# A change to a kernel

A Trainium2 kernel in Tile for eight cores. Each change is traced through the code before it is run; then its result is given, and at the end why.

## The inputs

From the reference program:

~~~python
D_MODEL = 1024
BATCH = 1
SEQ = 512
DEPTH = 1
CONV_GROUPS = 8
ATTN_HEADS = 8
HEAD_DIM = D_MODEL // (CONV_GROUPS + ATTN_HEADS)
CONV_WIDTH = CONV_GROUPS * HEAD_DIM
ATTN_WIDTH = ATTN_HEADS * HEAD_DIM
MIX_WIDTH = CONV_WIDTH + ATTN_WIDTH
IN_WIDTH = 3 * CONV_WIDTH + 3 * ATTN_WIDTH
CONV_K = 3
MOBA_BLOCK = 256
MOBA_TOPK = 3
ATTN_Q_CHUNK = 64
PEER_HEADS = 8
PEER_NKEYS = 128
PEER_N_EXPERTS = PEER_NKEYS * PEER_NKEYS
PEER_DKEY = 256
PEER_TOPK = 16
PEER_TOKEN_CHUNK = 128
NORM_EPS = 1e-6
NEG_INF = -1e30
kernel_name = "hybrid_conv_moba_peer_block"
_drawn_inputs = setup_float32
def setup_float32(seed: int = 0) -> dict:
    key = jax.random.key(0)
    ks = jax.random.split(key, 16)
    D = D_MODEL
    def nrm(k, shape, scale):
        return jax.random.normal(k, shape, jnp.float32) * scale
    return {
        "x": nrm(ks[0], (BATCH, SEQ, D), 1.0),
        "c": nrm(ks[1], (BATCH, D), 1.0),
        "ada_w": nrm(ks[2], (DEPTH, D, 6 * D), 0.5 * D ** -0.5),
        "ada_b": nrm(ks[3], (DEPTH, 6 * D), 0.02),
        "mix_pre_gain": 1.0 + nrm(ks[4], (DEPTH, D), 0.02),
        "mix_post_gain": 1.0 + nrm(ks[5], (DEPTH, D), 0.02),
        "w_in": nrm(ks[6], (DEPTH, D, IN_WIDTH), D ** -0.5),
        "conv_w": nrm(ks[7], (DEPTH, CONV_K, CONV_WIDTH), CONV_K ** -0.5),
        "group_gain": 1.0 + nrm(ks[8], (DEPTH, MIX_WIDTH), 0.02),
        "w_out": nrm(ks[9], (DEPTH, MIX_WIDTH, D), MIX_WIDTH ** -0.5),
        "ffn_pre_gain": 1.0 + nrm(ks[10], (DEPTH, D), 0.02),
        "ffn_post_gain": 1.0 + nrm(ks[11], (DEPTH, D), 0.02),
        "peer_wq": nrm(ks[12], (DEPTH, D, PEER_HEADS * PEER_DKEY), D ** -0.5),
        "peer_keys": nrm(ks[13], (DEPTH, PEER_HEADS, 2, PEER_NKEYS, PEER_DKEY // 2), (PEER_DKEY // 2) ** -0.5),
        "peer_u": nrm(ks[14], (DEPTH, PEER_N_EXPERTS, D), D ** -0.5),
        "peer_v": nrm(ks[15], (DEPTH, PEER_N_EXPERTS, D), D ** -0.5),
    }
def setup_float32(seed=0):
    import zlib
    import numpy as np
    out = dict(_drawn_inputs(seed))
    spreads = {}
    factors = {}
    for name, (base, spread) in spreads.items():
        noise = np.random.default_rng([zlib.crc32(name.encode()), seed]).standard_normal(out[name].shape)
        drawn = base * np.exp(spread * noise) if base else spread * noise
        out[name] = __import__('jax').numpy.asarray(drawn.astype(out[name].dtype))
    for name, factor in factors.items():
        out[name] = (out[name] * factor).astype(out[name].dtype)
    return out
def setup_inputs():
    return {k: jnp.asarray(v).astype(jnp.bfloat16) for k, v in setup_float32(0).items()}
~~~

## The kernel

This version passes the check below.

~~~python
import numpy as np
import ml_dtypes
from concourse import mybir
import concourse.bass as bass
FP = mybir.dt.float32
BF = mybir.dt.bfloat16
FR = mybir.dt.float32r
U32 = mybir.dt.uint32
AF = mybir.ActivationFunctionType
ALU = mybir.AluOpType
AX = mybir.AxisListType
GRP = [list(range(8))]
EPS = 1e-6
ALL = ("core_a", "core_b", "hbm")
def input_shard_spec():
    return {
        "x": (None, ALL, None),
        "peer_wq": (None, None, ALL),
        "peer_keys": (None, ALL, None, None, None),
        "peer_u": (None, ALL, None),
        "peer_v": (None, ALL, None),
    }
def _consts():
    p = np.arange(128)
    ident = np.eye(128)
    mask = np.where(p[None, :] <= p[:, None], 0.0, -1e30)
    blk = (p[:, None] // 64 == p[None, :] // 64).astype(np.float64)
    selb = np.zeros((128, 4, 64))
    for b in range(4):
        for m in range(64):
            j, bb = m // 4, m % 4
            if bb == b:
                selb[np.arange(8) * 16 + j, b, m] = 1.0
    same = (p[:, None] // 4 == p[None, :] // 4).astype(np.float64)
    return np.concatenate([ident, mask, blk, same, selb.reshape(128, 256)], axis=1).astype(ml_dtypes.bfloat16)
def kernel(tc, ins, outs):
    nc = tc.nc
    V, S, T, P, D = nc.vector, nc.scalar, nc.tensor, nc.gpsimd, nc.sync
    pid = nc.partition_id()
    PE, ACT, DVE = mybir.EngineType.PE, mybir.EngineType.Activation, mybir.EngineType.DVE
    def cc(stream, out, in_, **kw):
        with tc.collective(replica_groups=GRP, shared_outs=[out], sems=1, stream=stream) as c:
            (recv,) = c.sems
            inc = c.remote_dma_broadcast_einops(out, in_, remote_sem=recv, **kw)
            c.wait_inc(recv, inc, acquire=[out])
    def cc_many(stream, sends):
        with tc.collective(
            replica_groups=GRP, shared_outs=[o for o, _, _ in sends], sems=len(sends), stream=stream
        ) as c:
            inc = [
                c.remote_dma_broadcast_einops(o, i, remote_sem=r, **kw) for (o, i, kw), r in zip(sends, c.sems)
            ]
            for (o, _, _), r, n in zip(sends, c.sems, inc):
                c.wait_inc(r, n, acquire=[o])
    def gate(dma, on):
        tc.add_manual_dep(
            dma.ins, on.ins.name,
            mybir.DependencyInfo(mybir.DependencyClass.Sync, mybir.DependencyReason.DATA), reason="load order",
        )
    psp = tc.psum_pool(name="psum", bufs=6)
    ps = psp.__enter__()
    def bank(shape, dt=FP):
        return ps.tile(shape, dt, name="bank", tag="b")
    def ubank(shape, dt=FP):
        return ps.tile(shape, dt, name="ubank", tag="u", bufs=2)
    keepc = tc.sbuf_pool(name="keep", bufs=1)
    kp = keepc.__enter__()
    cst = kp.tile([128, 3 * 128 + 256], BF, name="cst")
    ident = kp.tile([128, 128], BF, name="ident")
    mask = cst[:, 0:128]
    selb = cst[:, 384:640].rearrange("p (b m) -> p b m", b=4)
    identf = kp.tile([128, 128], FP, name="identf")
    blk = cst[:, 128:256]
    ones = kp.tile([128, 128], BF, name="ones")
    samef = kp.tile([128, 128], FP, name="samef")
    io = kp.tile([128, 128, 16], BF, name="io")
    sel = kp.tile([128, 16], BF, name="sel")
    uv = [kp.tile([128, 2, 1024], BF, name=f"u{i}", tag=f"uv{i}") for i in range(8)]
    uT = kp.tile([128, 8, 2048], BF, name="uT", tag="uT")
    wqr = kp.tile([128, 8, 256], FR, name="wqr")
    kT = kp.tile([128, 2, 128], FR, name="kT")
    x1n = kp.tile([64, 4, 256], FP, name="x1n")
    gp2n = kp.tile([64, 256], FP, name="gp2n")
    x1 = kp.tile([128, 8, 64], FP, name="x1")
    h2b = [kp.tile([128, 4, 64], BF, name=f"h2b{h}") for h in range(2)]
    h2l = [kp.tile([128, 4, 64], BF, name=f"h2l{h}") for h in range(2)]
    h2bg = [kp.tile([128, 8, 4, 64], BF, name=f"h2bg{h}") for h in range(2)]
    h2lg = [kp.tile([128, 8, 4, 64], BF, name=f"h2lg{h}") for h in range(2)]
    gp2 = kp.tile([128, 8], FP, name="gp2")
    g2x = kp.tile([128, 2, 16, 4], FP, name="g2x")
    x1x = kp.tile([128, 2, 64, 4], FP, name="x1x")
    epsb = kp.tile([128, 1], FP, name="epsb")
    ctab = nc.inline_tensor(_consts(), name="ctab")
    mixc = tc.sbuf_pool(name="mix", bufs=1)
    mx = mixc.__enter__()
    ms = tc.manual_schedule(engines={PE, ACT, DVE, mybir.EngineType.SP, mybir.EngineType.Pool})
    ms.__enter__()
    vc = mx.tile([8, 128], BF, name="vc")
    va = mx.tile([56, 128], BF, name="va")
    vb = mx.tile([64, 128], BF, name="vb")
    rows = lambda ap: ap.rearrange("(a b) -> a b", b=128)
    xo = mx.tile([64, 1024], BF, name="xo")
    S.dma_start(out=vc[:], in_=rows(ins["c"][0]))
    S.dma_start(out=xo[:], in_=ins["x"][0])
    S.dma_start(out=ident[:], in_=ctab[:, 0:128])
    S.dma_start(out=va[0:8, :], in_=rows(ins["mix_pre_gain"][0]))
    S.dma_start(out=va[8:56, :], in_=rows(ins["ada_b"][0]))
    S.preload_act_table_set("natural_log_exp_and_others")
    V.memset(vb[:], 0.0)
    V.memset(epsb[:], EPS)
    V.memset(ones[:], 1.0)
    wadav = ins["ada_w"][0].rearrange("(k p) n -> p k n", p=128)
    wa = [mx.tile([128, 4, 256], BF, name=f"wa{h}") for h in range(2)]
    for h in range(2):
        D.dma_start(out=wa[h][:], in_=wadav[:, 4 * h : 4 * h + 4, bass.ds(pid * 256, 256)])
    wi = mx.tile([128, 8, 6, 64], BF, name="wi")
    winv = ins["w_in"][0].rearrange("(k p) (s r n) -> p k s r n", p=128, s=6, r=8)
    def wload(slot, sec):
        return D.dma_start(
            out=wi[:, :, slot, :], in_=winv[:, :, sec, bass.ds(pid, 1), :].rearrange("p k o n -> p k (o n)")
        )
    for slot, sec in ((1, 3), (3, 4), (0, 1), (2, 2)):
        wload(slot, sec)
    bulk = []
    def load(out, in_, on=None):
        d = D.dma_start(out=out, in_=in_)
        if len(bulk) > 2:
            gate(d, bulk[-3])
        if on is not None:
            gate(d, on)
        bulk.append(d)
    uview = ins["peer_u"][0].rearrange("(i p) d -> p i d", p=128)
    vview = ins["peer_v"][0].rearrange("(i p) d -> p i d", p=128)
    wb = mx.tile([128, 8, 512], BF, name="wb")
    wo = mx.tile([128, 8, 1024], BF, name="wo")
    wov = ins["w_out"][0].rearrange("(h r p) d -> h p r d", h=2, r=8)
    wq = mx.tile([128, 8, 256], BF, name="wq")
    keys = mx.tile([128, 2, 128], BF, name="keys")
    P.dma_start(out=vb[0:8, :], in_=rows(ins["mix_post_gain"][0]))
    P.dma_start(out=vb[8:16, :], in_=rows(ins["ffn_pre_gain"][0]))
    P.dma_start(out=vb[16:24, :], in_=rows(ins["ffn_post_gain"][0]))
    gg2 = ins["group_gain"][0].rearrange("(h r p) -> h r p", h=2, r=8)
    for h in range(2):
        P.dma_start(out=vb[24:32, h * 64 : (h + 1) * 64], in_=gg2[h])
    P.dma_start(out=vb[32:56, 0:64], in_=ins["conv_w"][0].rearrange("k (r p) -> (k r) p", r=8))
    P.iota(io[:], pattern=[[1, 128], [0, 16]], base=0, channel_multiplier=0, allow_small_or_imprecise_dtypes=True)
    P.tensor_copy(sel[:], ident[:, bass.ds(pid * 16, 16)])
    ups = {}
    def ut_t(i, bk):
        ups[i] = bk([128, 8, 128], BF)
        for k in range(8):
            T.transpose(ups[i][:, k, :], uv[i // 2][:, i % 2, k * 128 : (k + 1) * 128], ident[:])
    def ut_e(i, h, f):
        f(uT[:, h * 4 : h * 4 + 4, i * 128 : (i + 1) * 128], ups[i][:, h * 4 : h * 4 + 4, :])
    def ut(i, engs):
        ut_t(i, ubank)
        for h in range(2):
            ut_e(i, h, V.tensor_copy if engs[h] == "v" else S.copy)
    def warm(n, bk=ubank):
        wp = bk([128, 128])
        for _ in range(n):
            T.matmul(wp[:], ident[:], ident[:], start=True, stop=True)
    ss = mx.tile([64, 1], FP, name="ss")
    rs = mx.tile([64, 1], FP, name="rs")
    junk = mx.tile([64, 1024], BF, name="junk")
    xn = mx.tile([64, 1024], BF, name="xn")
    V.scalar_tensor_tensor(junk[:], xo[:], 1.0, xo[:], op0=ALU.mult, op1=ALU.mult, accum_out=ss[:])
    cps0 = ubank([128, 8], BF)
    T.transpose(cps0[:], vc[:], ident[0:8, 0:8])
    sg = mx.tile([128, 8], FP, name="sg")
    S.activation(sg[:], cps0[:], AF.Exp, scale=-1.0)
    S.activation(rs[:], ss[:], AF.Ln, scale=1.0 / 1024, bias=epsb[0:64])
    S.activation(rs[:], rs[:], AF.Exp, scale=-0.5)
    V.tensor_scalar_add(sg[:], sg[:], 1.0)
    V.reciprocal(sg[:], sg[:])
    V.tensor_mul(sg[:], cps0[:], sg[:])
    sc = mx.tile([128, 8, 2], BF, name="sc")
    V.tensor_copy(sc[:, :, 0], sg[:])
    V.tensor_sub(sc[:, :, 1], sg[:], sc[:, :, 0])
    V.tensor_scalar_mul(xn[:], xo[:], rs[:])
    def matvec(w, nb, name):
        mps = ubank([128, nb, 2])
        for i in range(nb):
            for k in range(8):
                T.matmul(mps[:, i, :], w(k)[:, i * 128 : (i + 1) * 128], sc[:, k, :], start=(k == 0), stop=(k == 7))
        mown = mx.tile([128, nb], FP, name=name)
        return mown, V.tensor_reduce(mown[:], mps[:], axis=AX.X, op=ALU.add)
    warm(19)
    m1o, m1i = matvec(lambda k: wa[k // 4][:, k % 4], 2, "m1o")
    xnT = [bank([128, 4, 64], BF) for _ in range(2)]
    for k in range(8):
        T.transpose(xnT[k // 4][:, k % 4, :], xn[:, k * 128 : (k + 1) * 128], ident[0:64, 0:64])
    xTo = [mx.tile([128, 4, 64], BF, name=f"xTo{h}") for h in range(2)]
    hT = [mx.tile([128, 8, 4, 64], BF, name=f"hT{h}") for h in range(2)]
    V.tensor_copy(xTo[0][:], xnT[0][:])
    S.copy(xTo[1][:], xnT[1][:])
    V.tensor_copy(identf[:], ident[:])
    mod1 = mx.tile([128, 16], FP, name="mod1")
    mod2 = mx.tile([128, 32], FP, name="mod2")
    cc_many(
        "m",
        [(mod1[:].rearrange("p (r i) -> p r i", r=8), m1o[:], dict(repeat="R p i -> S p R i"))]
        + [
            (
                hT[h][:].rearrange("p r k m -> p r (k m)"), xTo[h][:].rearrange("p k m -> p (k m)"),
                dict(repeat="R p f -> S p R f"),
            )
            for h in range(2)
        ],
    )
    vps = ubank([128, 56], BF)
    T.transpose(vps[:], va[:], ident[0:56, 0:56])
    vT = mx.tile([128, 56], FP, name="vT")
    V.tensor_copy(vT[:], vps[:])
    warm(24, bank)
    vps2 = ubank([128, 64], BF)
    T.transpose(vps2[:], vb[:], ident[0:64, 0:64])
    vT2 = mx.tile([128, 64], FP, name="vT2")
    ggo = mx.tile([128, 1], FP, name="ggo")
    dcw = mx.tile([64, 3, 64], FR, name="dcw")
    cwo = mx.tile([64, 3], FP, name="cwo")
    a1 = mx.tile([128, 8], FP, name="a1")
    shb = mx.tile([128, 8], BF, name="shb")
    bia = mx.tile([128, 3], FP, name="bia")
    bq = mx.tile([128, 1], FP, name="bq")
    wis = [mx.tile([128, 4, 64], BF, name=f"wis{k}") for k in range(8)]
    wit = [mx.tile([128, 2, 64], BF, name=f"wit{k}") for k in range(8)]
    V.tensor_add(mod1[:, 8:16], mod1[:, 8:16], vT[:, 16:24])
    a1i = V.scalar_tensor_tensor(a1[:], mod1[:, 8:16], 1.0, vT[:, 0:8], op0=ALU.add, op1=ALU.mult)
    V.tensor_add(shb[:], mod1[:, 0:8], vT[:, 8:16])
    bps = ubank([128, 3])
    def bias(m):
        for k in range(8):
            T.matmul(
                bps[:, m : m + 1], wi[:, k, 2 * m : 2 * m + 2, :].rearrange("p a n -> p (a n)"), shb[:, k : k + 1],
                start=(k == 0), stop=(k == 7),
            )
    for m in range(2):
        bias(m)
    for k in range(8):
        if k in (3, 6):
            S.activation(wis[k][:], wi[:, k, 0:4, :], AF.Copy, scale=a1[:, k : k + 1])
        else:
            V.tensor_scalar_mul(wis[k][:], wi[:, k, 0:4, :], a1[:, k : k + 1])
    V.tensor_copy(bia[:, 0:2], bps[:, 0:2])
    V.tensor_scalar_mul(bq[:], bia[:, 0:1], 0.125)
    v2i = V.tensor_copy(vT2[:], vps2[:])
    for k in range(3):
        P.tensor_copy(cwo[:, k : k + 1], vT2[0:64, bass.ds(pid + 32 + k * 8, 1)])
    P.tensor_copy(ggo[:], vT2[:, bass.ds(pid + 24, 1)])
    pt = [bank([128, 512]) for _ in range(3)]
    def proj(m, k):
        return T.matmul(
            pt[m][:].rearrange("p (r n) -> p r n", r=8),
            (wis[k][:, 2 * m : 2 * m + 2] if m < 2 else wit[k][:]).rearrange("p a n -> p (a n)"), hT[k // 4][:, :, k % 4, :], start=(k == 0), stop=(k == 7),
        )
    for h in range(2):
        for m in (1, 0):
            for k in range(4 * h, 4 * h + 4):
                proj(m, k)
    for slot, sec in ((5, 5), (4, 0)):
        gate(wload(slot, sec), a1i)
    load(cst[:], ctab[:, 128:768], on=a1i)
    load(keys[:], ins["peer_keys"][0, 0].rearrange("s n k -> n s k"))
    load(wq[:], ins["peer_wq"][0].rearrange("(k p) n -> p k n", p=128))
    for h in range(2):
        load(wb[:, :, h * 256 : (h + 1) * 256], wadav[:, :, bass.ds(pid * 512 + (2048 + h * 256), 256)])
    for g in range(2):
        for h in range(2):
            load(wo[h * 64 : (h + 1) * 64, g * 4 : g * 4 + 4, :], wov[h, :, g * 4 : g * 4 + 4, :])
    qs = [mx.tile([128, 128 * (3 - 2 * h)], BF, name=f"qs{h}") for h in range(2)]
    gcs = mx.tile([64, 512], FP, name="gcs")
    gbs = mx.tile([64, 512], FP, name="gbs")
    ks = mx.tile([128, 512], BF, name="ks")
    vs = mx.tile([128, 4, 64], BF, name="vs")
    def wscale(k, e):
        e.tensor_scalar(wit[k][:], wi[:, k, 4:6, :], a1[:, k : k + 1], None, op0=ALU.mult)
    V.tensor_scalar_add(ks[64:128, :], pt[1][64:128, :], bia[64:128, 1:2])
    for k in (0, 5, 1, 6, 2, 7, 3, 4):
        wscale(k, V if k < 5 else P)
    S.activation(qs[1][64:128, :], pt[0][64:128, 384:512], AF.Identity, scale=0.125, bias=bq[64:128])
    S.activation(qs[0][64:128, :], pt[0][64:128, 0:384], AF.Identity, scale=0.125, bias=bq[64:128])
    S.activation(gcs[:], pt[0][0:64, :], AF.Identity, bias=bia[0:64, 0:1])
    for k in range(3):
        P.tensor_scalar(dcw[:, k, :], ident[0:64, 0:64], cwo[:, k : k + 1], None, op0=ALU.mult)
    P.tensor_copy(samef[:], cst[:, 256:384])
    e64 = mx.tile([128, 64], FP, name="e64")
    P.memset(e64[:], 64.0 * EPS)
    epsc = mx.tile([128, 1], FP, name="epsc")
    P.memset(epsc[:], 0.0)
    P.memset(epsc[0:64, :], EPS)
    dz = mx.tile([128, 4, 128], BF, name="dz")
    P.memset(dz[:], 0.0)
    P.tensor_copy(wqr[:], wq[:])
    sps_ = {}
    def smask(i):
        sps_[i] = (bank if i else ubank)([128, 512])
        T.matmul(sps_[i][:, i * 128 : (i + 1) * 128], ident[:], mask, start=True, stop=False)
    def score(i):
        n = (i + 1) * 128
        qi = qs[1][64:128, :] if i == 3 else qs[0][64:128, i * 128 : n]
        if i:
            T.matmul(sps_[i][:, 0 : i * 128], qi, ks[64:128, 0 : i * 128], start=False, stop=False)
        T.matmul(sps_[i][:, i * 128 : n], qi, ks[64:128, i * 128 : n], start=False, stop=True)
    for i in (3, 2, 1, 0):
        smask(i)
    proj(2, 0)
    for i in (3, 2, 1, 0):
        score(i)
    bias(2)
    for k in range(1, 8):
        proj(2, k)
    vT_ = mx.tile([128, 512], BF, name="vT_")
    vp = ubank([128, 4, 64], BF)
    def vtr():
        for t in range(4):
            T.transpose(vp[:, t, :], vT_[64:128, t * 128 : (t + 1) * 128], ident[64:128, 64:128])
    u = mx.tile([64, 514], FR, name="uconv")
    V.memset(u[:, 0:2].bitcast(FP), 0.0)
    nbs, zs, pes, pts, yps = {}, {}, {}, {}, {}
    def smax(i):
        n = (i + 1) * 128
        nb = mx.tile([128, 1], FP, name=f"nb{i}")
        V.tensor_reduce(nb[:], sps_[i][:, 0:n], axis=AX.X, op=ALU.max, negate=True)
        nbs[i] = nb
    def sexp(i):
        n = (i + 1) * 128
        pe = mx.tile([128, 512], BF, name=f"pe{i}")
        z = mx.tile([128, 1], FP, name=f"z{i}")
        S.activation(pe[:, 0:n], sps_[i][:, 0:n], AF.Exp, bias=nbs[i][:], accum_out=z[:])
        zs[i] = z
        pes[i] = pe
    def sdz(i):
        P.tensor_scalar(dz[:, i, 64:128], e64[:], zs[i][:], zs[i][:], op0=ALU.mult, op1=ALU.mult)
    ptp = {}
    def spt(i):
        pp = bank([128, 512], BF)
        for b in range(i + 1):
            T.transpose(pp[:, b * 128 : (b + 1) * 128], pes[i][:, b * 128 : (b + 1) * 128], ident[:])
        ptp[i] = pp
    def sptc(i, eng):
        n = (i + 1) * 128
        pt_ = mx.tile([128, 512], BF, name=f"pts{i}")
        (S.copy if eng == "s" else V.tensor_copy)(pt_[:, 0:n], ptp[i][:, 0:n])
        pts[i] = pt_
    def spv(i):
        h, o = i // 2, i % 2 * 128
        if h not in yps:
            yps[h] = bank([128, 256])
        for b in range(i + 1):
            T.matmul(
                yps[h][64:128, o : o + 128], vs[:, b, :], pts[i][:, b * 128 : (b + 1) * 128], start=(b == 0), stop=(b == i)
            )
    sq = mx.tile([128, 512], BF, name="sq")
    rg = mx.tile([128, 512], FP, name="rgn")
    yn = mx.tile([128, 512], BF, name="yn")
    gps_ = {}
    def yconv(h):
        c = slice(h * 256, (h + 1) * 256)
        V.tensor_mul(yps[h][0:64, :], cps[0:64, c], gbs[:, c])
    def gnorm_a(h):
        S.activation(sq[:, h * 256 : (h + 1) * 256], yps[h][:], AF.Square)
    def gnorm_z(h):
        gp = bank([128, 256])
        for j in range(2):
            T.matmul(gp[:, j * 128 : (j + 1) * 128], dz[:, 2 * h + j, :], ident[:], start=j == 0, stop=False)
        gps_[h] = gp
    def gnorm_m(h):
        T.matmul(gps_[h][:], blk, sq[:, h * 256 : (h + 1) * 256], start=False, stop=True)
    def gnorm_r(h):
        c = slice(h * 256, (h + 1) * 256)
        S.activation(rg[:, c], gps_[h][:], AF.Ln, scale=1.0 / 64, bias=epsc[:])
        S.activation(rg[:, c], rg[:, c], AF.Exp, scale=-0.5)
    def gnorm_y(h):
        c = slice(h * 256, (h + 1) * 256)
        return V.scalar_tensor_tensor(yn[:, c], yps[h][:], ggo[:], rg[:, c], op0=ALU.mult, op1=ALU.mult)
    def conv():
        cps = bank([128, 512])
        for k in range(3):
            T.matmul(cps[0:64, :], dcw[:, k, :], u[:, k : k + 512], start=(k == 0), stop=(k == 2))
        return cps
    smax(3)
    sexp(3)
    smax(2)
    sexp(2)
    smax(1)
    smax(0)
    V.scalar_tensor_tensor(u[:, 2:514], pt[1][0:64, :], bia[0:64, 1:2], gcs[:], op0=ALU.add, op1=ALU.mult)
    V.tensor_copy(bia[:, 2:3], bps[:, 2:3])
    spt(3)
    sexp(1)
    sptc(3, "v")
    S.activation(vT_[64:128, :], pt[2][64:128, :], AF.Identity, bias=bia[64:128, 2:3])
    cps = conv()
    vtr()
    spt(2)
    spt(1)
    V.tensor_copy(vs[:], vp[:])
    sexp(0)
    sptc(2, "v")
    S.activation(gbs[:], pt[2][0:64, :], AF.Identity, bias=bia[0:64, 2:3])
    spt(0)
    sptc(1, "v")
    sptc(0, "s")
    for i in (3, 2, 1, 0):
        sdz(i)
    spv(3)
    spv(2)
    yconv(1)
    spv(1)
    spv(0)
    yconv(0)
    m2o, _ = matvec(lambda k: wb[:, k], 4, "m2o")
    gnorm_z(1)
    gnorm_z(0)
    gnorm_a(1)
    gnorm_m(1)
    gnorm_a(0)
    gnorm_r(1)
    gnorm_m(0)
    gnorm_y(1)
    gnorm_r(0)
    yni = gnorm_y(0)
    yr = mx.tile([128, 8, 64], BF, name="yr")
    cc_many(
        "y",
        [
            (mod2[:].rearrange("p (r i) -> p r i", r=8), m2o[:], dict(repeat="R p i -> S p R i")),
            (yr[:], yn[:], dict(rearrange="R p (S f) -> S p R f")),
        ],
    )
    for i in range(4):
        load(uv[i][:], uview[:, 2 * i : 2 * i + 2, :], on=yni if i == 0 else None)
    kps = ubank([128, 2, 128], BF)
    for s in range(2):
        T.transpose(kps[:, s, :], keys[:, s, :], ident[:])
    xop = bank([128, 8, 64], BF)
    for k in range(8):
        T.transpose(xop[:, k, :], xo[:, k * 128 : (k + 1) * 128], ident[0:64, 0:64])
    warm(42)
    V.tensor_copy(kT[:], kps[:])
    S.copy(x1[:], xop[:])
    V.tensor_add(mod2[:], mod2[:], vT[:, 24:56])
    g1, sh2, sc2, g2 = (mod2[:, s * 8 : s * 8 + 8] for s in range(4))
    gp1 = mx.tile([128, 8], FP, name="gp1")
    V.tensor_mul(gp1[:], g1, vT2[:, 0:8])
    a2 = mx.tile([128, 8], FP, name="a2")
    V.scalar_tensor_tensor(a2[:], sc2, 1.0, vT2[:, 8:16], op0=ALU.add, op1=ALU.mult)
    V.tensor_mul(gp2[:], g2, vT2[:, 16:24])
    H = [slice(0, 4), slice(4, 8)]
    ops = [bank([128, 4, 64]) for _ in range(2)]
    s2 = [[mx.tile([128, 4, 64], BF, name=f"sqc{n}{h}") for h in range(2)] for n in range(2)]
    rr = [mx.tile([128, 64], FP, name=f"rc{n}") for n in range(2)]
    bc = lambda a, h: a[:, H[h]].unsqueeze(2).to_broadcast([128, 4, 64])
    rb = lambda r: r[:, None, :].to_broadcast([128, 4, 64])
    t1 = mx.tile([128, 8, 64], FP, name="t1")
    t2 = mx.tile([128, 8, 64], FP, name="t2")
    t3 = mx.tile([128, 8, 64], FP, name="t3")
    for h in range(2):
        for k in range(4):
            for r in range(8):
                kk = h * 4 + k
                T.matmul(ops[h][:, k, :], wo[:, r, kk * 128 : (kk + 1) * 128], yr[:, r, :], start=(r == 0), stop=(r == 7))
        S.activation(s2[0][h][:], ops[h][:], AF.Square)
        V.tensor_tensor(t1[:, H[h]], ops[h][:], bc(gp1, h), op=ALU.mult)
    sp1 = bank([128, 64])
    for k in range(8):
        T.matmul(sp1[:], ones[:], s2[0][k // 4][:, k % 4, :], start=(k == 0), stop=(k == 7))
    S.activation(rr[0][:], sp1[:], AF.Ln, scale=1.0 / 1024, bias=epsb[:])
    S.activation(rr[0][:], rr[0][:], AF.Exp, scale=-0.5)
    for i in range(3):
        ut_t(i, ubank if i < 2 else bank)
    ut_e(0, 0, S.copy)
    sp2 = bank([128, 64])
    for e, c in ((V, slice(0, 5)), (P, slice(5, 8))):
        e.tensor_tensor(
            t1[:, c], t1[:, c], rr[0][:, None, :].to_broadcast([128, c.stop - c.start, 64]), op=ALU.mult
        )
    for h in range(2):
        V.tensor_tensor(x1[:, H[h]], x1[:, H[h]], t1[:, H[h]], op=ALU.add)
        S.activation(s2[1][h][:], x1[:, H[h]], AF.Square)
        for k in range(4):
            T.matmul(sp2[:], ones[:], s2[1][h][:, k, :], start=(h == 0 and k == 0), stop=(h == 1 and k == 3))
    for h in range(2):
        V.tensor_tensor(t2[:, H[h]], x1[:, H[h]], bc(a2, h), op=ALU.mult)
    for h in range(2):
        ut_e(1, h, V.tensor_copy)
    S.activation(rr[1][:], sp2[:], AF.Ln, scale=1.0 / 1024, bias=epsb[:])
    S.activation(rr[1][:], rr[1][:], AF.Exp, scale=-0.5)
    for i in range(3, 8):
        ut_t(i, bank)
    ut_e(0, 1, S.copy)
    for i in range(2, 6):
        for h in range(2):
            ut_e(i, h, S.copy)
    for h in range(2):
        V.tensor_tensor(t2[:, H[h]], t2[:, H[h]], rb(rr[1]), op=ALU.mult)
        V.tensor_tensor(h2b[h][:], t2[:, H[h]], bc(sh2, h), op=ALU.add)
    for h in range(2):
        V.tensor_tensor(t3[:, H[h]], t2[:, H[h]], bc(sh2, h), op=ALU.add)
        V.tensor_tensor(h2l[h][:], t3[:, H[h]], h2b[h][:], op=ALU.subtract)
    for i in range(6, 8):
        for h in range(2):
            ut_e(i, h, V.tensor_copy)
    cc_many(
        "b",
        [
            (
                dst[h][:].rearrange("p r k m -> p r (k m)"), src[h][:].rearrange("p k m -> p (k m)"),
                dict(repeat="R p f -> S p R f"),
            )
            for dst, src in ((h2bg, h2b), (h2lg, h2l))
            for h in range(2)
        ],
    )
    mixc.__exit__(None, None, None)
    ffnc = tc.sbuf_pool(name="ffn", bufs=1, reuse_waits="tile")
    fx = ffnc.__enter__()
    vw = [kp.tile([128, 2, 1024], BF, name=f"vw{i}", tag=f"uv{i}") for i in range(8)]
    def vload(i, on=None):
        load(vw[i][:], vview[:, 2 * i : 2 * i + 2, :], on=on)
    ge = [fx.tile([128, n, 512], BF, name=f"ge{n}") for n in (12, 4)]
    abk = {}
    def amat_k(i, h):
        if h == 0:
            abk[i] = bank([128, 512])
        for k in range(4 * h, 4 * h + 4):
            T.matmul(
                abk[i][:].rearrange("p (r m) -> p r m", r=8), uT[:, k, i * 128 : (i + 1) * 128], h2bg[h][:, :, k % 4, :],
                start=(k == 0), stop=(k == 7),
            )
    def gelu(i):
        S.activation(ge[i // 12][:, i % 12, :], abk[i][:], AF.Gelu_apprx_tanh)
    def amat(i):
        amat_k(i, 0)
        amat_k(i, 1)
        gelu(i)
    h2p = [fx.tile([128, 512], FR, name=f"h2p{k}") for k in range(8)]
    qT = [fx.tile([128, 512], FR, name=f"qT{s}") for s in range(2)]
    def repack(k, eng):
        h = k // 4
        return eng.tensor_tensor(
            h2p[k][:].rearrange("p (r m) -> p r m", r=8), h2bg[h][:, :, k % 4, :], h2lg[h][:, :, k % 4, :], op=ALU.add
        )
    qps = []
    def qproj(k):
        if k == 0:
            qps.extend(bank([128, 512]) for _ in range(2))
        for s in range(2):
            T.matmul(qps[s][:], wqr[:, k, s * 128 : (s + 1) * 128], h2p[k][:], start=(k == 0), stop=(k == 6))
    def qevac():
        for s, f in ((0, S.copy), (1, V.tensor_copy)):
            f(
                qT[s][:].rearrange("p (q r j) -> p q r j", q=4, r=8),
                qps[s][:].rearrange("p (r q j) -> p q r j", r=8, q=4),
            )
    v1 = fx.tile([128, 4, 2, 16], FP, name="v1")
    i16 = fx.tile([128, 4, 2, 16], U32, name="i16")
    cand = fx.tile([128, 4, 80], FP, name="cand")
    t16 = fx.tile([128, 4, 16], FP, name="t16")
    p16 = fx.tile([128, 4, 16], U32, name="p16")
    spb = {}
    def scores(q):
        spb[q] = bank([128, 256])
        for s in range(2):
            T.matmul(
                spb[q][:, s * 128 : (s + 1) * 128], qT[s][:, q * 128 : (q + 1) * 128], kT[:, s, :], start=True, stop=True
            )
    def topk(h):
        tmp = fx.tile([128, 4, 128], FP, name="tmp")
        tmc = fx.tile([128, 2, 80], FP, name="tmc")
        sides = [(2 * h + j, s, spb[2 * h + j][:, s * 128 : (s + 1) * 128]) for j in range(2) for s in range(2)]
        for j in range(2):
            for n, (q, s, src) in list(enumerate(sides))[2 * j : 2 * j + 2]:
                V.max(v1[:, q, s, 0:8], src)
            for n, (q, s, src) in list(enumerate(sides))[2 * j : 2 * j + 2]:
                V.match_replace(tmp[:, n], v1[:, q, s, 0:8], src, -3e38)
            for n, (q, s, src) in list(enumerate(sides))[2 * j : 2 * j + 2]:
                V.max(v1[:, q, s, 8:16], tmp[:, n])
            for n, (q, s, src) in list(enumerate(sides))[2 * j : 2 * j + 2]:
                V.max_index(i16[:, q, s, 0:8], v1[:, q, s, 0:8], src)
                V.max_index(i16[:, q, s, 8:16], v1[:, q, s, 8:16], tmp[:, n])
        qq = (2 * h, 2 * h + 1)
        for q in qq:
            a, b = v1[:, q, 0, :], v1[:, q, 1, :]
            V.tensor_tensor(
                cand[:, q, 0:64].rearrange("p (i j) -> p i j", i=8),
                a[:, 0:8].unsqueeze(2).to_broadcast([128, 8, 8]), b[:, None, 0:8].to_broadcast([128, 8, 8]), op=ALU.add,
            )
            V.tensor_scalar_add(cand[:, q, 64:72], b[:, 8:16], a[:, 0:1])
            V.tensor_scalar_add(cand[:, q, 72:80], a[:, 8:16], b[:, 0:1])
        for q in qq:
            V.max(t16[:, q, 0:8], cand[:, q, :])
        for q in qq:
            V.match_replace(tmc[:, q % 2], t16[:, q, 0:8], cand[:, q, :], -3e38)
        for q in qq:
            V.max(t16[:, q, 8:16], tmc[:, q % 2])
        for q in qq:
            V.max_index(p16[:, q, 0:8], t16[:, q, 0:8], cand[:, q, :])
            V.max_index(p16[:, q, 8:16], t16[:, q, 8:16], tmc[:, q % 2])
    rT = [fx.tile([128, 2, 3, 16], BF, name=f"rT{h}") for h in range(2)]
    def lookup(h):
        qq = slice(2 * h, 2 * h + 2)
        sm = lambda name, dt=FP: fx.tile([128, 2, 16], dt, name=name, bufs=2)
        te, rt = sm("te"), fx.tile([128, 3, 2, 16], BF, name="rt", bufs=2)
        zz = fx.tile([128, 2], FP, name="zz", bufs=2)
        V.tensor_tensor(te[:], t16[:, qq], t16[:, qq, 0:1].to_broadcast([128, 2, 16]), op=ALU.subtract)
        th, tr_ = sm("th"), sm("tr")
        S.activation(th[:], te[:], AF.Tanh, scale=0.5)
        hi, lo, hf, lf, m9, m8 = sm("hi", U32), sm("lo", U32), sm("hf"), sm("lf"), sm("m9"), sm("m8")
        V.tensor_single_scalar(hi[:], p16[:, qq], 3, op=ALU.logical_shift_right)
        V.tensor_single_scalar(lo[:], p16[:, qq], 7, op=ALU.bitwise_and)
        V.tensor_copy(hf[:], hi[:])
        V.tensor_copy(lf[:], lo[:])
        ij = fx.tile([128, 2, 2, 16], BF, name="ij", bufs=2)
        ib = fx.tile([128, 2, 2, 16], BF, name="ib", bufs=2)
        V.tensor_single_scalar(m9[:], hf[:], 9.0, op=ALU.is_equal)
        V.tensor_scalar(m8[:], hf[:], 8.0, 8.0, op0=ALU.is_equal, op1=ALU.mult)
        V.scalar_tensor_tensor(ij[:, 1], hf[:], 9.0, lf[:], op0=ALU.is_lt, op1=ALU.mult)
        V.scalar_tensor_tensor(m9[:], lf[:], 8.0, m9[:], op0=ALU.add, op1=ALU.mult)
        V.scalar_tensor_tensor(hf[:], hf[:], 8.0, hf[:], op0=ALU.is_lt, op1=ALU.mult)
        V.tensor_tensor(ij[:, 1], ij[:, 1], m8[:], op=ALU.add)
        V.tensor_copy(ib[:].rearrange("p s q k -> p q s k"), i16[:, qq])
        V.tensor_tensor(ij[:, 0], hf[:], m9[:], op=ALU.add)
        eq = fx.tile([128, 4, 16, 16], BF, name="eq")
        f4 = lambda t_: t_[:].rearrange("p s q k -> p (s q) k")
        V.tensor_tensor(
            eq[:], io[:, None, 0:16, :].to_broadcast([128, 4, 16, 16]),
            f4(ij).unsqueeze(2).to_broadcast([128, 4, 16, 16]), op=ALU.is_equal,
        )
        V.tensor_tensor(eq[:], eq[:], f4(ib).unsqueeze(3).to_broadcast([128, 4, 16, 16]), op=ALU.mult)
        with nc.allow_low_precision(reason="small integers, one nonzero term"):
            V.tensor_reduce(
                rt[:, 0:2].rearrange("p f q k -> p (f q) k"), eq[:].rearrange("p a m k -> p a k m"), axis=AX.X, op=ALU.add
            )
        V.tensor_scalar(tr_[:], th[:], -1.0, 1.0, op0=ALU.mult, op1=ALU.add)
        V.reciprocal(tr_[:], tr_[:])
        V.scalar_tensor_tensor(te[:], th[:], 1.0, tr_[:], op0=ALU.add, op1=ALU.mult)
        V.tensor_reduce(zz[:], te[:], axis=AX.X, op=ALU.add)
        V.reciprocal(zz[:], zz[:])
        V.tensor_tensor(rt[:, 2], te[:], zz[:].unsqueeze(2).to_broadcast([128, 2, 16]), op=ALU.mult)
        rg8 = fx.tile([128, 8, 96], BF, name=f"rg8{h}")
        send = (rg8[:], rt[:].rearrange("p f q k -> p (f q k)"), dict(repeat="R p f -> S p R f"))
        return rg8, send
    rgps = {}
    def unpack_a(h, rg8):
        rgps[h] = fx.tile([128, 6, 8, 16], BF, name="rgp", bufs=2)
        S.copy(rgps[h][:].rearrange("p a r k -> p r a k"), rg8[:].rearrange("p r (a k) -> p r a k", a=6))
    def unpack_b(h):
        rps = ubank([128, 6, 16])
        for a in range(6):
            T.matmul(rps[:, a, :], rgps[h][:, a].rearrange("p r k -> p (r k)"), sel[:], start=True, stop=True)
        S.copy(rT[h][:].rearrange("p q f j -> p f q j"), rps[:].rearrange("p (f q) j -> p f q j", q=2))
    ohs, gos, grs, ws, yrs, tail = {}, {}, {}, {}, {}, []
    def onehot(q):
        oh = fx.tile([128, 2, 128, 16], BF, name="oh", bufs=2)
        ohs[q] = oh
        brd = lambda f: rT[q // 2][:, q % 2, f, :][:, None, :].to_broadcast([128, 128, 16])
        V.tensor_tensor(oh[:, 0], io[:], brd(0), op=ALU.is_equal)
        V.tensor_tensor(oh[:, 0], oh[:, 0], brd(2), op=ALU.mult)
        V.tensor_tensor(oh[:, 1], io[:], brd(1), op=ALU.is_equal)
    def gpart(q, j4, sends=()):
        if j4 == 0:
            gos[q] = fx.tile([128, 128, 16], BF, name="go", bufs=2)
        gps = ubank([128, 4, 128])
        for jj in range(4):
            j = j4 * 4 + jj
            T.matmul(gps[:, jj, :], ohs[q][:, 1, :, j], ohs[q][:, 0, :, j], start=True, stop=True)
        S.copy(gos[q][:, :, j4 * 4 : j4 * 4 + 4].rearrange("p i j -> p j i"), gps[:])
        if j4 == 3:
            gr = fx.tile([128, 8, 256], BF, name="gr", bufs=2)
            gsend = (gr[:], gos[q][:].rearrange("p (s i) j -> p s (i j)", s=8), dict(rearrange="R p S f -> S p R f"))
            cc_many("g", [*sends, gsend])
            grs[q] = gr
    def wmul(q, h):
        if h == 0:
            ws[q] = [fx.tile([128, n * 8, 16], BF, name=f"ws{n}", bufs=2) for n in (12, 4)]
        i0, n = (0, 12) if h == 0 else (12, 4)
        V.tensor_tensor(
            ws[q][h][:].rearrange("p (i r) j -> p i r j", r=8),
            ge[h][:].rearrange("p i (r m) -> p i r m", r=8)[:, :, :, q * 16 : (q + 1) * 16],
            grs[q][:].rearrange("p r (i j) -> p i r j", i=16)[:, i0 : i0 + n], op=ALU.mult,
        )
    def ymat(q, extra=()):
        extra = list(extra)
        W = [w[:].rearrange("p (i r) j -> p i (r j)", r=8) for w in ws[q]]
        ysd = tail[0][:, 0, q, :]
        for h in range(2):
            for c0, n in ((512, 256), (768, 256)) if q == 3 and h == 1 else ((h * 512, 512),):
                yp = bank([128, 512])
                for i in range(16):
                    T.matmul(
                        yp[:, 0:n], W[i // 12][:, i % 12], vw[i // 2][:, i % 2, c0 : c0 + n],
                        start=(i == 0), stop=(i == 15),
                    )
                    if i % 4 == 3 and extra:
                        extra.pop(0)()
                S.copy(ysd[:, c0 : c0 + n], yp[:, 0:n])
            if q == 3:
                c = slice(h * 512, (h + 1) * 512)
                cc("so"[h], tail[0][:, 1, q, c], ysd[:, c], rearrange="R (S j) f -> S (R j) f")
        yrs[q] = tail[0][:, 1, q, :]
        if q < 3:
            cc("s", yrs[q], ysd, rearrange="R (S j) f -> S (R j) f")
    outv = outs[0][0].rearrange("(r q j) (b n) -> q (j b) r n", r=8, q=4, b=4)
    fqs = {}
    def store_a(q):
        fps = bank([64, 256])
        for b in range(4):
            fi = T.matmul(
                fps[:], selb[:, b, :], yrs[q][:, b * 256 : (b + 1) * 256], start=(b == 0), stop=(b == 3)
            )
        fq = fx.tile([64, 256], FP, name="fq", bufs=2)
        f2 = fx.tile([64, 1], FP, name="f2", bufs=2)
        S.activation(fq[:], fps[:], AF.Square, accum_out=f2[:])
        fqs[q] = (fps, fq, f2)
        return fi
    def og(q):
        return tail[0][0:64, 2:4].rearrange("p a q n -> p (a q n)")[:, q * 2048 : (q + 1) * 2048].rearrange(
            "p (r n) -> p r n", r=8
        )
    def store_b(q):
        fps, fq, f2 = fqs[q]
        tps_ = bank([64, 1])
        T.matmul(tps_[:], samef[0:64, 0:64], f2[:], start=True, stop=True)
        r = fx.tile([64, 1], FP, name="fr", bufs=2)
        S.activation(r[:], tps_[:], AF.Ln, scale=1.0 / 1024, bias=epsb[0:64])
        S.activation(r[:], r[:], AF.Exp, scale=-0.5)
        V.scalar_tensor_tensor(fq[:], fps[:], r[:], gp2n[:], op0=ALU.mult, op1=ALU.mult)
        oq = fx.tile([64, 256], BF, name="oq", bufs=2)
        V.tensor_tensor(oq[:], fq[:], x1n[:, q, :], op=ALU.add)
        cc("o", og(q), oq[:], repeat="R p n -> S p R n")
    def out(q):
        return D.dma_start(out=outv[q], in_=og(q))
    S.preload_act_table_set("gelu_apprx_tanh_and_others")
    vg = repack(0, V)
    for k, e in ((2, P), (1, V), (3, P)):
        repack(k, e)
    for k, e in ((4, V), (7, P), (5, V), (6, V)):
        repack(k, e)
    for i in range(4, 8):
        load(uv[i][:], uview[:, 2 * i : 2 * i + 2, :], on=vg if i == 4 else None)
    for i in range(8):
        vload(i)
    P.tensor_copy(
        g2x[:].rearrange("p e j b -> p j b e"),
        gp2[:].rearrange("p (b e) -> p b e", e=2)[:, None].to_broadcast([128, 16, 4, 2]),
    )
    for e in range(2):
        P.tensor_copy(x1x[:, e], x1[:].rearrange("p (b e) m -> p e m b", e=2)[:, e])
    G = lambda q, j4: (lambda: gpart(q, j4))
    for i in range(3):
        amat_k(i, 0)
    amat_k(0, 1)
    gelu(0)
    for k in (0, 1, 2, 3, 4, 5, 7, 6):
        qproj(k)
    qevac()
    amat_k(1, 1)
    gelu(1)
    scores(0)
    amat_k(2, 1)
    gelu(2)
    scores(1)
    topk(0)
    amat(3)
    scores(2)
    scores(3)
    ut(8, "ss")
    amat(4)
    ut(9, "ss")
    rg0, r0 = lookup(0)
    cc_many("r", [r0])
    topk(1)
    amat(5)
    ut(10, "ss")
    amat(6)
    ut(11, "ss")
    amat(7)
    unpack_a(0, rg0)
    amat(8)
    unpack_b(0)
    onehot(0)
    ut(12, "ss")
    amat(9)
    ut(13, "ss")
    amat(10)
    ut(14, "ss")
    gpart(0, 0)
    rg1, r1 = lookup(1)
    amat_k(11, 0)
    gpart(0, 1)
    amat_k(11, 1)
    gelu(11)
    ut(15, "ss")
    gpart(0, 2)
    amat_k(12, 0)
    gpart(0, 3, [r1])
    amat_k(12, 1)
    gelu(12)
    onehot(1)
    amat(13)
    unpack_a(1, rg1)
    amat_k(14, 0)
    amat_k(14, 1)
    gelu(14)
    unpack_b(1)
    gpart(1, 0)
    amat_k(15, 0)
    gpart(1, 1)
    amat_k(15, 1)
    gelu(15)
    gpart(1, 2)
    wmul(0, 0)
    gpart(1, 3)
    onehot(2)
    S.preload_act_table_set("natural_log_exp_and_others")
    wmul(0, 1)
    tail.append(kp.tile([128, 4, 4, 1024], BF, name="tail", tag="uT"))
    fp_ = bank([64, 2, 128])
    for e in range(2):
        T.transpose(fp_[:, e, :], g2x[:, e].rearrange("p j b -> p (j b)"), identf[:])
    S.copy(gp2n[:].rearrange("p (e n) -> p e n", e=2), fp_[:])
    for h in range(2):
        xp = bank([64, 2, 2, 128])
        for qq in range(2):
            for e in range(2):
                T.transpose(
                    xp[:, qq, e], x1x[:, e, (2 * h + qq) * 16 : (2 * h + qq + 1) * 16].rearrange("p j b -> p (j b)"),
                    identf[:],
                )
        S.copy(x1n[:, 2 * h : 2 * h + 2].rearrange("p q (e n) -> p q e n", e=2), xp[:])
    onehot(3)
    for h in range(2):
        wmul(1, h)
    nop = lambda: None
    SA = lambda q: (lambda: store_a(q))
    SB = lambda q: (lambda: (store_b(q), out(q) if q < 2 else None))
    ymat(0, [nop, G(2, 0), G(2, 1), G(2, 2), G(2, 3)])
    for h in range(2):
        wmul(2, h)
    ymat(1, [nop, G(3, 0), G(3, 1), G(3, 2), G(3, 3), SA(0), SB(0)])
    for h in range(2):
        wmul(3, h)
    ymat(2, [nop, nop, nop, SA(1), SB(1)])
    ymat(3, [nop, nop, nop, SA(2), SB(2)])
    fi = store_a(3)
    gate(out(2), fi)
    store_b(3)
    out(3)
    ms.__exit__(None, None, None)
    ffnc.__exit__(None, None, None)
    keepc.__exit__(None, None, None)
    psp.__exit__(None, None, None)
~~~

## The check

Each version is built for the chip and then run in the instruction-level simulator with its race detector on. The run must end, and the outputs must be finite and agree with the reference within bounds. A version can fail by a data race, a semaphore race, a deadlock, NaN or inf, wrong values, a read of memory that it has not written, or a refusal by the build. The simulator fills memory that was never written with NaN and refuses most reads of bytes that still belong to an earlier tile. Tile gives a tile its slot at its first write; tiles of one tag take their slots in the order in which the code first writes them, while other ready work may be reordered; a deadlock over slots is found when the kernel is built.

## Change 1, to the kernel above

~~~diff
--- before.py
+++ after.py
@@ -447,6 +447,8 @@
     a2 = mx.tile([128, 8], FP, name="a2")
     V.scalar_tensor_tensor(a2[:], sc2, 1.0, vT2[:, 8:16], op0=ALU.add, op1=ALU.mult)
     V.tensor_mul(gp2[:], g2, vT2[:, 16:24])
+    for e in range(2):
+        V.tensor_copy(g2x[:, e], gp2[:, None, e::2].to_broadcast([128, 16, 4]))
     H = [slice(0, 4), slice(4, 8)]
     ops = [bank([128, 4, 64]) for _ in range(2)]
     s2 = [[mx.tile([128, 4, 64], BF, name=f"sqc{n}{h}") for h in range(2)] for n in range(2)]
@@ -471,6 +473,10 @@
     for i in range(3):
         ut_t(i, ubank if i < 2 else bank)
     ut_e(0, 0, S.copy)
+    fp_ = bank([64, 2, 128])
+    for e in range(2):
+        T.transpose(fp_[:, e, :], g2x[:, e].rearrange("p j b -> p (j b)"), identf[:])
+    S.copy(gp2n[:].rearrange("p (e n) -> p e n", e=2), fp_[:])
     sp2 = bank([128, 64])
     for e, c in ((V, slice(0, 5)), (P, slice(5, 8))):
         e.tensor_tensor(
@@ -487,8 +493,18 @@
         ut_e(1, h, V.tensor_copy)
     S.activation(rr[1][:], sp2[:], AF.Ln, scale=1.0 / 1024, bias=epsb[:])
     S.activation(rr[1][:], rr[1][:], AF.Exp, scale=-0.5)
+    for e in range(2):
+        S.copy(x1x[:, e], x1[:, e::2, :].rearrange("p b m -> p m b"))
     for i in range(3, 8):
         ut_t(i, bank)
+    xps = []
+    for h in range(2):
+        xp = ubank([64, 2, 2, 128])
+        for qq in range(2):
+            for e in range(2):
+                c = slice((2 * h + qq) * 16, (2 * h + qq + 1) * 16)
+                T.transpose(xp[:, qq, e], x1x[:, e, c].rearrange("p j b -> p (j b)"), identf[:])
+        xps.append(xp)
     ut_e(0, 1, S.copy)
     for i in range(2, 6):
         for h in range(2):
@@ -502,6 +518,8 @@
     for i in range(6, 8):
         for h in range(2):
             ut_e(i, h, V.tensor_copy)
+    for h in range(2):
+        V.tensor_copy(x1n[:, 2 * h : 2 * h + 2].rearrange("p q (e n) -> p q e n", e=2), xps[h][:])
     cc_many(
         "b",
         [
@@ -685,25 +703,26 @@
         extra = list(extra)
         W = [w[:].rearrange("p (i r) j -> p i (r j)", r=8) for w in ws[q]]
         ysd = tail[0][:, 0, q, :]
-        for h in range(2):
-            for c0, n in ((512, 256), (768, 256)) if q == 3 and h == 1 else ((h * 512, 512),):
-                yp = bank([128, 512])
-                for i in range(16):
-                    T.matmul(
-                        yp[:, 0:n], W[i // 12][:, i % 12], vw[i // 2][:, i % 2, c0 : c0 + n],
-                        start=(i == 0), stop=(i == 15),
-                    )
-                    if i % 4 == 3 and extra:
-                        extra.pop(0)()
-                S.copy(ysd[:, c0 : c0 + n], yp[:, 0:n])
-            if q == 3:
-                c = slice(h * 512, (h + 1) * 512)
-                cc("so"[h], tail[0][:, 1, q, c], ysd[:, c], rearrange="R (S j) f -> S (R j) f")
         yrs[q] = tail[0][:, 1, q, :]
+        a2a = dict(rearrange="R (S j) f -> S (R j) f")
+        cols = ((0, 512), (512, 512)) if q < 3 else ((0, 512), (512, 256), (768, 256))
+        for c0, n in cols:
+            yp = bank([128, 512])
+            for i in range(16):
+                T.matmul(
+                    yp[:, 0:n], W[i // 12][:, i % 12], vw[i // 2][:, i % 2, c0 : c0 + n],
+                    start=(i == 0), stop=(i == 15),
+                )
+                if i % 4 == 3 and extra:
+                    extra.pop(0)()
+            S.copy(ysd[:, c0 : c0 + n], yp[:, 0:n])
         if q < 3:
-            cc("s", yrs[q], ysd, rearrange="R (S j) f -> S (R j) f")
+            cc_many("s", [(yrs[q], ysd, a2a)])
+        else:
+            sends = [(yrs[q][:, c0 : c0 + n], ysd[:, c0 : c0 + n], a2a) for c0, n in cols]
+            cc_many("s", [sends[0], osend[2], *sends[1:]])
     outv = outs[0][0].rearrange("(r q j) (b n) -> q (j b) r n", r=8, q=4, b=4)
-    fqs = {}
+    fqs, osend = {}, {}
     def store_a(q):
         fps = bank([64, 256])
         for b in range(4):
@@ -713,23 +732,24 @@
         fq = fx.tile([64, 256], FP, name="fq", bufs=2)
         f2 = fx.tile([64, 1], FP, name="f2", bufs=2)
         S.activation(fq[:], fps[:], AF.Square, accum_out=f2[:])
-        fqs[q] = (fps, fq, f2)
+        fg = fx.tile([64, 256], FP, name="fg", bufs=2)
+        V.tensor_tensor(fg[:], fps[:], gp2n[:], op=ALU.mult)
+        fqs[q] = (fg, f2)
         return fi
     def og(q):
         return tail[0][0:64, 2:4].rearrange("p a q n -> p (a q n)")[:, q * 2048 : (q + 1) * 2048].rearrange(
             "p (r n) -> p r n", r=8
         )
     def store_b(q):
-        fps, fq, f2 = fqs[q]
+        fg, f2 = fqs[q]
         tps_ = bank([64, 1])
         T.matmul(tps_[:], samef[0:64, 0:64], f2[:], start=True, stop=True)
         r = fx.tile([64, 1], FP, name="fr", bufs=2)
         S.activation(r[:], tps_[:], AF.Ln, scale=1.0 / 1024, bias=epsb[0:64])
         S.activation(r[:], r[:], AF.Exp, scale=-0.5)
-        V.scalar_tensor_tensor(fq[:], fps[:], r[:], gp2n[:], op0=ALU.mult, op1=ALU.mult)
         oq = fx.tile([64, 256], BF, name="oq", bufs=2)
-        V.tensor_tensor(oq[:], fq[:], x1n[:, q, :], op=ALU.add)
-        cc("o", og(q), oq[:], repeat="R p n -> S p R n")
+        V.scalar_tensor_tensor(oq[:], fg[:], r[:], x1n[:, q, :], op0=ALU.mult, op1=ALU.add)
+        osend[q] = (og(q), oq[:], dict(repeat="R p n -> S p R n"))
     def out(q):
         return D.dma_start(out=outv[q], in_=og(q))
     S.preload_act_table_set("gelu_apprx_tanh_and_others")
@@ -742,12 +762,6 @@
         load(uv[i][:], uview[:, 2 * i : 2 * i + 2, :], on=vg if i == 4 else None)
     for i in range(8):
         vload(i)
-    P.tensor_copy(
-        g2x[:].rearrange("p e j b -> p j b e"),
-        gp2[:].rearrange("p (b e) -> p b e", e=2)[:, None].to_broadcast([128, 16, 4, 2]),
-    )
-    for e in range(2):
-        P.tensor_copy(x1x[:, e], x1[:].rearrange("p (b e) m -> p e m b", e=2)[:, e])
     G = lambda q, j4: (lambda: gpart(q, j4))
     for i in range(3):
         amat_k(i, 0)
@@ -814,28 +828,23 @@
     wmul(0, 0)
     gpart(1, 3)
     onehot(2)
+    wmul(0, 1)
     S.preload_act_table_set("natural_log_exp_and_others")
-    wmul(0, 1)
     tail.append(kp.tile([128, 4, 4, 1024], BF, name="tail", tag="uT"))
-    fp_ = bank([64, 2, 128])
-    for e in range(2):
-        T.transpose(fp_[:, e, :], g2x[:, e].rearrange("p j b -> p (j b)"), identf[:])
-    S.copy(gp2n[:].rearrange("p (e n) -> p e n", e=2), fp_[:])
-    for h in range(2):
-        xp = bank([64, 2, 2, 128])
-        for qq in range(2):
-            for e in range(2):
-                T.transpose(
-                    xp[:, qq, e], x1x[:, e, (2 * h + qq) * 16 : (2 * h + qq + 1) * 16].rearrange("p j b -> p (j b)"),
-                    identf[:],
-                )
-        S.copy(x1n[:, 2 * h : 2 * h + 2].rearrange("p q (e n) -> p q e n", e=2), xp[:])
     onehot(3)
     for h in range(2):
         wmul(1, h)
     nop = lambda: None
     SA = lambda q: (lambda: store_a(q))
-    SB = lambda q: (lambda: (store_b(q), out(q) if q < 2 else None))
+    def send(q):
+        cc_many("o", [osend[q]])
+        out(q)
+    def SB(q):
+        def f():
+            store_b(q)
+            if q < 2:
+                send(q)
+        return f
     ymat(0, [nop, G(2, 0), G(2, 1), G(2, 2), G(2, 3)])
     for h in range(2):
         wmul(2, h)
@@ -847,7 +856,7 @@
     fi = store_a(3)
     gate(out(2), fi)
     store_b(3)
-    out(3)
+    send(3)
     ms.__exit__(None, None, None)
     ffnc.__exit__(None, None, None)
     keepc.__exit__(None, None, None)
~~~

### Trace

1. The hunks in order.
 - After `gp2`: two V copies fill `g2x[:, e]`, [128,16,4], from `gp2[:, None, e::2]`.
 - After `ut_e(0, 0, S.copy)`: `fp_` takes a tag "b" bank, with two transposes and an S copy into `gp2n`.
 - After the second `rr[1]` activation: S fills `x1x`. After `ut_t(3..7)`, eight transposes go into two tag "u" banks `xps`.
 - Before collective "b": V copies `xps` into `x1n`.
 - `ymat`: one column loop, and the q=3 sends are merged with `osend[2]` in one `cc_many("s", ...)`.
 - `store_a`/`store_b`: new `fg` [64,256] fp32 bufs=2; `store_b` records `osend[q]` and sends nothing.
 - The Pool copies to `g2x`/`x1x` and the late `fp_`/`xp` block are removed; `wmul(0, 1)` moves above the table preload.
 - `send(q)`, a new `SB`, and `send(3)` at the end.

2. Does `g2x` keep its layout? The old form viewed `gp2` as `(b e)`, so column 2b+e went to `g2x[p, e, j, b]`. The new `gp2[:, None, e::2]` is [128,1,4] with columns e, e+2, e+4, e+6, broadcast over j=16. e=0 gives 0,2,4,6 and e=1 gives 1,3,5,7, as before. `V.tensor_mul(gp2[:], g2, vT2[:, 16:24])` stands directly before. V to V carries a real hazard, since the Trainium skill's VectorE page says DRAIN does not make a same-engine read-after-write safe. Both operands are ordinary tile accesses outside any critical section, so Tile places that wait.

3. Early `gp2n`: the transposes need `identf`, written by `V.tensor_copy(identf[:], ident[:])` in the mix phase, well earlier. Output is [64,2,128] fp32, 1024 bytes, in one bank. Each input `p (j b)` is 64 wide, so the output has 64 partitions. `S.copy(gp2n...)` covers e·128+n for both e. Its first reader is now `store_a`, much later. Closed.

4. Could `fp_` starve tag "b" (6 slots)? First-write order here is `xop`, `ops0`, `ops1`, `sp1`, `ups[2]`, `fp_`, `sp2`, `ups[3]`..`ups[7]`.
 - `sp2` is seventh; `xop` is freed by `S.copy(x1[:], xop[:])`, ahead in S order.
 - `ups[3]`, `ups[4]` and `ups[5]` can take the slots of `ops0`, `ops1` and `sp1`, whose readers (Square, the `t1` multiply, Ln) precede.
 - `ups[6]`, if it must follow `ups[2]` in rotation, waits on S evacuating `ups[2]` in `ut_e(2, h, S.copy)`. S reaches that after Ln, Exp, the two `x1x` copies and `ut_e(0, 1)`. Those need `sp2`, `x1` and `ups[0]`, all produced by PE or V before `ut_t(3)`. PE is not waited on in return.
 - `ups[7]` follows `fp_`, freed by the `gp2n` copy, still earlier.
 No cycle.

5. Tag "u" (2 slots): `ups[0]` and `ups[1]` hold both. `xps[0]` and `xps[1]` need both released.
 - `ups[1]` is read by `ut_e(1, h, V.tensor_copy)`, which precedes V's `t2` times `rr[1]`.
 - `ups[0]` is last read by `ut_e(0, 1, S.copy)`. In code this stands after the `xp` transposes, so is it blocked by them? S's preceding instructions are the `x1x` copies, which read only `x1`. S does not wait for `xps`, so S reaches the copy while PE waits.
 - V reads `xps` after `ut_e(6..7)`. PE issues `ut_t(6..7)` before `xps`, and nothing in V before the `x1n` copies awaits later PE work.
 - The next "u" user is `ut(8, "ss")`, after those copies.
 This closes in either slot order.

6. `x1x` values: `x1[:, e::2, :]` is [128,4,64] with k=2b+e, rearranged to [128,64,4]; the destination `x1x[:, e]` is [128,64,4]. This equals the removed `(b e)` form. Both `V.tensor_tensor(x1[:, H[h]]...)` adds stand earlier and `x1` is not rewritten later. For h=1, qq=1, c = slice(48, 64), [128,16,4], i.e. 64 columns. The bank tile [64,2,2,128] fp32 is 2048 bytes, exactly one bank. The `x1n` slice [64,2,(2 128)] matches. V and S can both reach PSUM, and the two pieces are fp32 in and out.

7. Space in the ffn phase, bytes per partition, 32-byte rounding.
 - keep: constants and `sel` 1280+256+512+256+512+4096+32 = 6944; `uv` and `uT` 65536; `wqr`, `kT` 9216; `x1n`, `gp2n`, `x1` 7168; `h2b`, `h2l` 2048; gathered pair 16384; `gp2`, `g2x`, `x1x`, `epsb` 2624. Total 109920.
 - ffn: `ge`, `h2p` 32768; `qT` 4096; `v1`..`p16` 2816; `tmp`, `tmc` 2688; `rT` 384; nine small tags 2304; `rt`, `zz`, `ij`, `ib` 960; `eq` 2048; `rg8` 3072; `rgp` 3072; `oh` 16384; `go`, `gr`, `ws` 24576; `fq`, `f2`, `fr`, `oq` 3200; new `fg` 2048. Total 100416.
 Sum 210336. The Trainium skill's SBUF page gives about 208 KiB = 212992 usable. About 2,500 bytes remain, so it fits, narrowly. `tail` is 32768 bytes, the size of `uT`'s slot.

8. The epilogue: old (fps·r·gp2n)+x1n; new `fg` = fps·gp2n, then `fg*r + x1n`. Same algebra in fp32. `fg` and `x1n` both start at partition 0, so VectorE's two-quadrant hazard does not arise. `fps` is read by S (Square) and V (multiply) in one bank; PSUM forbids simultaneous reads, and Tile's bank tracking serializes two engines on one bank. `fq` is now written and not read, which is harmless.

9. Is `osend[2]` set when `ymat(3)` ends? Its `extra` has five entries. The columns loop offers 3·4=12 pops; pop 4 is `store_a(2)`, pop 5 `store_b(2)`. Yes. `sends` has three entries, so the list is yrs 0:512, og(2), yrs 512:768, yrs 768:1024, with four semaphores, one per entry by `sems=len(sends)`. Each is waited with its own increment.

10. Overlap: yrs is `tail[:, 1, 3]`; og(2) is flat 4096:6144 of `tail[0:64, 2:4]`; ysd is `tail[:, 0, 3]`. Disjoint. `S.copy` of each column piece precedes the sends. `oq` bufs=2: `oq(2)` reuses `oq(0)`, sent in `ymat(1)`; `oq(3)` reuses `oq(1)`, sent in `ymat(2)`. `oq(2)` is still unsent when `ymat(3)` runs, but nothing claims its slot before the merged send.

11. Could the end cycle? `store_a(3)` needs yrs[3], acquired by the "s" collective, which needs `oq(2)`. `oq(2)` needs `store_a(2)` on yrs[2], sent at the end of `ymat(2)`. `gate(out(2), fi)` makes that load wait for `store_a(3)`'s last matmul, which does not need out(2). Then `send(3)` issues the broadcast and `out(3)`. Every core runs the same collective order. All four outputs are stored: 0 and 1 by `SB`, then 2, 3.

12. Moved `wmul(0, 1)` is V work and the preload S work. It reads `ge[1]` after `gelu(15)` and `grs[0]`, both earlier. The removed Pool block had only `gp2n`/`x1n` as consumers, now fed in steps 3 and 6.

13. Weighing: no fault found. The riskiest new access is the `xps` claim of both "u" banks while `ups[0]` is still held; `ut_e(0, 1, S.copy)` closes it because S awaits no `xps` work. Residual risk is the margin of about 2,500 bytes and the stepped slices at build. A pass is forecast.

Verdict before the run: it passes the check (chance of passing: 88 in 100).

### Result

The version passed the check.

## Why change 1 passed

A near version produced NaN or inf:

~~~text
concourse.bass_interp.WorkerFailure: Worker process crashed during simulation: 1 (exit code 1), 2 (exit code 1), 3 (exit code 1), 4 (exit code 1), 5 (exit code 1), 6 (exit code 1), 7 (exit code 1), 8 (exit code 1)
Worker 1 raised bass_rust.NonfiniteError: ubank_841 has 32768 nan elements, 100%
(The other workers' errors are in this exception's `raised`, and on stderr.)
~~~

From that version to this one:

~~~diff
--- before.py
+++ after.py
@@ -494,4 +494,6 @@
     S.activation(rr[1][:], sp2[:], AF.Ln, scale=1.0 / 1024, bias=epsb[:])
     S.activation(rr[1][:], rr[1][:], AF.Exp, scale=-0.5)
+    for e in range(2):
+        S.copy(x1x[:, e], x1[:, e::2, :].rearrange("p b m -> p m b"))
     for i in range(3, 8):
         ut_t(i, bank)
@@ -504,6 +506,4 @@
                 T.transpose(xp[:, qq, e], x1x[:, e, c].rearrange("p j b -> p (j b)"), identf[:])
         xps.append(xp)
-    for e in range(2):
-        S.copy(x1x[:, e], x1[:, e::2, :].rearrange("p b m -> p m b"))
     ut_e(0, 1, S.copy)
     for i in range(2, 6):
~~~

The easiest break was the read of `x1x` by the eight PE transposes into `xps`, now moved into the mix phase. Two rules decide it: a read is tied only to writes that stand earlier in the code, and, by the check, memory that was never written holds NaN. Tile derives a dependency from the write it has already traced, so a later `S.copy` cannot feed an earlier transpose.

In the passing version, `S.copy(x1x[:, e], x1[:, e::2, :].rearrange("p b m -> p m b"))` stands after the last `rr[1]` activation. That is before `for i in range(3, 8)` and before `T.transpose(xp[:, qq, e], ...)`. Both `x1` additions precede it, so the values are final, and no later line rewrites `x1`.

The near version placed the same two copies after `xps.append(xp)`. Its transposes therefore read a buffer nothing had filled. The message fits: `ubank_841 has 32768 nan elements, 100%`, and one `xp` tile is 64·2·2·128 = 32768 elements in a tag "u" bank. The message names no line, and the count alone would also fit `kps` or `vp`; the only lines that differ are the `x1x` copies, and they leave unfilled what the `xps` transposes read.

Before the change, `x1x` was filled by Pool's `P.tensor_copy(x1x[:, e], ...)` in the ffn phase, ahead of the late transposes. Neither version was run on a chip.

The trace in hindsight. The forecast was right. Step 6 came nearest to deciding it: it checked the `x1x` layout and that both `x1` additions come first. Step 1 lists the copies before the transposes, in code order, but neither step 6 nor step 5 uses that order as the reason why the transposes read filled memory; step 4 only mentions the copies ahead of `ut_e(0, 1)`. Step 13 ranked the "claim of both "u" banks" as riskiest instead of this order.

Step 11 is false in "makes that load wait": `out(2)` is a store, from `og(2)` to `outv[2]`. Step 7's sums recount to 109920 + 100416 = 210336. The pass settles, for build and simulator, step 13's doubts about the margin of about 2,500 bytes and the stepped slices, and step 5's slot question.

To carry over. When a layout copy and the transposes that read it are moved together to an earlier place, check that the copy still stands before its first reader in code order and after the last write of its source.
